# A change to a kernel

A Trainium2 kernel in raw Bass. Each change is traced through the code before it is run; then its result is given, and at the end why.

## The inputs

From the reference program:

~~~python
D_MODEL = 1024
BATCH = 1
SEQ = 512
DEPTH = 2
CHUNK = 64
N_MIXERS = 2
EPS = 1e-6
A_HEADS = 16
A_HEAD_DIM = 64
A_KV_HEADS = 2
A_GROUP = A_HEADS // A_KV_HEADS
A_WINDOW = 128
A_WINDOW_CHUNKS = A_WINDOW // CHUNK
ROPE_THETA = 500000.0
ROPE_DIM = A_HEAD_DIM // 4
A_Q_COLS = A_HEADS * A_HEAD_DIM
A_KV_COLS = A_KV_HEADS * A_HEAD_DIM
A_IN_COLS = A_Q_COLS + 2 * A_KV_COLS
R_HEADS = 4
R_QK_DIM = D_MODEL // R_HEADS
R_V_DIM = 2 * D_MODEL // R_HEADS
R_ROT_BASE = 10000.0
R_QK_COLS = R_HEADS * R_QK_DIM
R_V_COLS = R_HEADS * R_V_DIM
R_IN_COLS = 2 * R_QK_COLS + 2 * R_V_COLS
D_FF = 2816
CONV_WIDTH = 3
N_A_LAYERS = (DEPTH + 1) // 2
N_B_LAYERS = DEPTH // 2
kernel_name = "hybrid_swa_sink_retention_convffn"
_drawn_inputs = setup_inputs
def setup_inputs(seed: int = 0) -> dict:
    key = jax.random.key(seed)
    ks = jax.random.split(key, 14)
    f32 = jnp.float32
    def w(k, shape, fan_in):
        return jax.random.normal(k, shape, f32) * (fan_in ** -0.5)
    return {
        "x": jax.random.normal(ks[0], (BATCH, SEQ, D_MODEL), f32),
        "norm1_g": 1.0 + 0.02 * jax.random.normal(ks[1], (DEPTH, D_MODEL), f32),
        "norm2_g": 1.0 + 0.02 * jax.random.normal(ks[2], (DEPTH, D_MODEL), f32),
        "attn_w_qkv": w(ks[3], (N_A_LAYERS, D_MODEL, A_IN_COLS), D_MODEL),
        "attn_w_o": w(ks[4], (N_A_LAYERS, A_Q_COLS, D_MODEL), A_Q_COLS),
        "attn_q_gain": 1.0 + 0.02 * jax.random.normal(ks[5], (N_A_LAYERS, A_HEAD_DIM), f32),
        "attn_k_gain": 1.0 + 0.02 * jax.random.normal(ks[6], (N_A_LAYERS, A_HEAD_DIM), f32),
        "attn_sinks": 0.5 * jax.random.normal(ks[7], (N_A_LAYERS, A_HEADS), f32),
        "ret_w_in": w(ks[8], (N_B_LAYERS, D_MODEL, R_IN_COLS), D_MODEL),
        "ret_w_o": w(ks[9], (N_B_LAYERS, R_V_COLS, D_MODEL), R_V_COLS),
        "ffn_w_up": w(ks[10], (DEPTH, D_MODEL, 2 * D_FF), D_MODEL),
        "ffn_conv_w": w(ks[11], (DEPTH, CONV_WIDTH, 1, 2 * D_FF), CONV_WIDTH),
        "ffn_conv_b": 0.01 * jax.random.normal(ks[12], (DEPTH, 2 * D_FF), f32),
        "ffn_w_down": w(ks[13], (DEPTH, D_FF, D_MODEL), D_FF),
    }
def setup_inputs(seed=0):
    import zlib
    import numpy as np
    out = dict(_drawn_inputs(seed))
    spreads = {}
    factors = {'attn_q_gain': 8.0,
     'attn_k_gain': 8.0,
     'attn_sinks': 8.0,
     'ffn_conv_b': 4.667,
     'norm2_g': 2.923}
    for name, (base, spread) in spreads.items():
        noise = np.random.default_rng([zlib.crc32(name.encode()), seed]).standard_normal(out[name].shape)
        drawn = base * np.exp(spread * noise) if base else spread * noise
        out[name] = __import__('jax').numpy.asarray(drawn.astype(out[name].dtype))
    for name, factor in factors.items():
        out[name] = (out[name] * factor).astype(out[name].dtype)
    return out
~~~

## The kernel

This version passes the check below. Parts that the changes do not touch are left out, as marked.

~~~python
from contextlib import ExitStack
import numpy as np
import concourse.bass as bass
from concourse import mybir
F32 = mybir.dt.float32
F32R = mybir.dt.float32r
ALU = mybir.AluOpType
ACT = mybir.ActivationFunctionType
AX = mybir.AxisListType
P = 128
D = 1024
S = 512
KT = D // P
PT = S // P
EPS = 1e-6
CHUNK = 64
NCH = S // CHUNK
A_DH, A_KVH = 64, 2
A_ROT = A_DH // 4
A_SCALE = A_DH ** -0.5
ROPE_THETA = 500000.0
R_HEADS = 4
R_QK = D // R_HEADS
R_V = 2 * D // R_HEADS
R_BASE = 10000.0
RV_T = R_V // P
D_FF = 2816
FT = D_FF // P
KH = FT // 2
UW = 2048
DW = KH * P
KVC = 256
KV_ACT = 3
WARM_COLS = 256
WARM_MMS = 6
PAIR_KV = 0
PAIR_Q = 1
PAIR_WO = 3
PAIR_UP = (5, 40)
PAIR_DN = (5 + FT // 2, 40 + FT // 2)
PAIR_RET = PAIR_DN[0] + KT
assert PAIR_RET == 24 and PAIR_RET + 4 * R_HEADS == PAIR_UP[1]
C_DMAS = 6
NORM_A, NORM_F0, NORM_R, NORM_F1 = range(4)
SQ_BASE = (0, KT, 2 * KT, 3 * KT + R_HEADS * RV_T)
SQ_HEAD = 3 * KT
XE_WH, XE_WO, XE_DN0 = 0, KT, 2 * KT
XE_RO = 3 * KT
XE_DN1 = 3 * KT + R_HEADS * KT
TD_QKV = 0
TD_WO = 9
TD_UP0 = TD_WO + 12
TD_RO = TD_UP0 + FT
TD_UP1 = TD_RO + 6 * R_HEADS
ST_A, ST_F0, ST_R, ST_HEAD, ST_F1 = 0, 1, 2, 3, 3 + R_HEADS
BC_F0, BC_R, BC_HEAD, BC_F1 = 0, 1, 2, 2 + R_HEADS
def trunk(nc, xT, w_kv, w_q, w_ao, w_up0, w_dn0, w_ret, w_up1, w_dn1, gains, conv, gain_col, gain_rot, sinks,
          ident_d, rot_a, rot_r, decay, out):
    ctx = ExitStack()
    with ctx:
        def sb(name, shape, dt=F32, scope=ctx):
            return scope.enter_context(nc.sbuf_tensor(name, shape, dt))
        def sem(name):
            return ctx.enter_context(nc.semaphore(name))
# ... lines 65 to 79 left out
        rcol = sb("rcol", [P, 2, PT])
        rbc = sb("rbc", [P, 2, S])
        ps = ctx.enter_context(nc.psum_tensor("ps", [P, 8, S], F32))
# ... lines 83 to 155 left out
        w_hi_ok, w_lo_ok, w_used = sem("w_hi_ok"), sem("w_lo_ok"), sem("w_used")
        tile_done = sem("tile_done")
        h_hi_ok, h_ready = sem("h_hi_ok"), sem("h_ready")
        sq_ok, ssum_ok = sem("sq_ok"), sem("ssum_ok")
        col_done, var_ok, r_ok, bc_done, bc_ok = (sem(n) for n in ("col_done", "var_ok", "r_ok", "bc_done", "bc_ok"))
        xe_ok = sem("xe_ok")
        v_ok, ve_ok = sem("v_ok"), sem("ve_ok")
        evar_ok = sem("evar_ok")
        ksq_ok, kss_ok, kvar_ok, ks_ok, kn_ok, krot_ok = (sem(n) for n in (
# ... lines 165 to 184 left out
        def q_bank(n):
            return (4, 6, 5, 7)[n] if n < PT else 6 + n % 2
        def q_sums(eng, n):
            if n % PT < PT - 1:
                eng.wait_ge(tile_done, TD_QKV + 3 * (n // PT + 1) + n % PT + 1)
            else:
                eng.wait_ge(w_used, 2 * (n // PT + 2))
        def w_sums(eng, h, m):
            if m % 4 < 3:
                eng.wait_ge(tile_done, TD_WO + 3 * (2 * h + m // 4) + m % 4 + 1)
            else:
                eng.wait_ge(w_used, 2 * (PAIR_WO + h) + m // 4 + 1)
        def w_bank(h, m):
            return m % 4 if h else 6 + m % 2
        def score_bank(g, par):
            return 2 * (g % 2) + par
        KT_BANK, TT_BANK, PV_BANK = 2, 4, 5
        GROUPS = [(g // NCH, g % NCH) for g in range(A_KVH * NCH)]
        def kv_cols(k):
            return 1, slice(k * KVC, (k + 1) * KVC)
# ... lines 205 to 215 left out
        def _(sp):
            def load(src, pair, s, cols):
                sp.wait_ge(w_lo_ok, 2 * pair + s - 1)
                sp.dma_start(raw[:, s, 0:cols], src).then_inc(w_loaded[s], 16)
            for k in range(KT):
# ... lines 221 to 223 left out
                if k + 1 >= KV_ACT:
                    kv_load(sp, k + 1)
            sp.dma_start(raw[:, 0, 0:UW // 2], w_q[0][:, 0:UW // 2]).then_inc(q_in, 16)
            sp.dma_start(raw[:, 0, UW // 2:UW], w_q[0][:, UW // 2:UW]).then_inc(w_loaded[0], 16 * (PAIR_Q + 1))
            load(w_q[1], PAIR_Q, 1, UW)
            for s in range(2):
                load(w_q[2 + s], PAIR_Q + 1, s, UW)
            for j in range(2):
                for s in range(2):
                    load(w_ao[2 * j + s], PAIR_WO + j, s, UW)
            def rows(src, i):
                return src[bass.ds(i, 1), :, :].rearrange("o p f -> (o p) f")
            def mlp(layer, w_up, w_dn):
                with sp.Fori(0, FT // 2) as j:
                    for s in range(2):
                        load(rows(w_up, 2 * j + s), PAIR_UP[layer] + j, s, UW)
                with sp.Fori(0, KT) as j:
                    for s in range(2):
                        load(rows(w_dn, 2 * j + s), PAIR_DN[layer] + j, s, DW)
            mlp(0, w_up0, w_dn0)
            with sp.Fori(0, 4 * R_HEADS) as j:
                for s in range(2):
                    load(rows(w_ret, 2 * j + s), PAIR_RET + j, s, UW)
            mlp(1, w_up1, w_dn1)
            for m in range(KT):
                sp.wait_ge(xe_ok, XE_DN1 + m + 1)
                sp.dma_start(out[m], x[:, m, :]).then_inc(o_out, 16)
            sp.wait_ge(o_out, 16 * KT)
        @block.scalar
        def _(act):
            act.dma_start(gain[:, :, :], gains).then_inc(g_in, 16)
            for k in range(1, KV_ACT):
                kv_load(act, k)
            def split(pair, s, cols):
                act.wait_ge(w_loaded[s], 16 * (pair + 1))
                act.wait_ge(w_used, 2 * pair + s - 1)
                nc.scalar.activation(w_hi[:, s, 0:cols], raw[:, s, 0:cols], ACT.Copy).then_inc(w_hi_ok, 1)
            def hi_part(norm, m):
                nc.scalar.activation(h_hi[:, m, :], x[:, m, :], ACT.Copy,
                                     scale=gain[:, norm, m:m + 1]).then_inc(h_hi_ok, 1)
            def hi_tile(norm, m):
                hi_part(norm, m)
                square(SQ_BASE[norm], m, x[:, m, :])
            def square(base, m, src):
                n = base + m
                if not (isinstance(n, int) and n < 2):
                    act.wait_ge(ssum_ok, n - 1)
                nc.scalar.activation(sq[:, m % 2, :], src, ACT.Square).then_inc(sq_ok, 1)
            def broadcast_out(n, which, bank=7):
                act.wait_ge(bc_done, n + 1)
                nc.scalar.activation(rbc[:, which, :], ps[:, bank, :], ACT.Copy).then_inc(bc_ok, 1)
            act.wait_ge(warm_ok, 1)
            nc.scalar.activation(warm[:, :], warm[:, :], ACT.Copy)
# ... lines 277 to 292 left out
            def x_square(k):
                nc.scalar.activation(xsq[:, k, :], x[:, k, :], ACT.Square).then_inc(sq_ok, 1)
# ... lines 295 to 411 left out
            def mlp(layer, last_layer):
                up, dn = PAIR_UP[layer], PAIR_DN[layer]
                def up_pair(j, s, cols, first=False):
                    i = 2 * j + s
                    f = FT * layer + i
                    if first and s == 0:
                        broadcast_out(BC_F1 if layer else BC_F0, 0)
                    for ab in range(2):
                        act.wait_ge(u_ok, 2 * f + ab + 1)
                        c = cvec[:, layer, bass.ds(i, 1), 4 * ab + 2:4 * ab + 4].rearrange("p o f -> p (o f)")
                        nc.scalar.activation(y[:, ab, :], u[:, ab, 2:S + 2], ACT.Identity,
                                             scale=c[:, 0:1], bias=c[:, 1:2]).then_inc(yb_ok, 1)
                    split(up + j + 1, s, cols)
                    act.wait_ge(y_ok, 2 * f + 1)
                    nc.scalar.activation(y[:, 0, :], y[:, 0, :], ACT.Gelu).then_inc(ge_ok, 1)
                    act.wait_ge(gp_ok, f + 1)
                    nc.scalar.activation(g_hi[:, bass.ds(i, 1), :].rearrange("p o f -> p (o f)"), gp[:, :],
                                         ACT.Copy).then_inc(ghi_ok, 1)
                for s in range(2):
                    up_pair(0, s, UW, first=True)
                with act.Fori(1, FT // 2 - 1) as j:
                    for s in range(2):
                        up_pair(j, s, UW)
                for s in range(2):
                    up_pair(FT // 2 - 1, s, DW)
                def down(m, e, cols):
                    if cols:
                        split(dn + m + 1, 0, cols)
                    if not last_layer:
                        act.wait_ge(ssum_ok, SQ_BASE[NORM_R] + m - 1)
                        act.wait_ge(xe_ok, XE_DN0 + m + 1)
                        gv = gain[:, NORM_R, bass.ds(m, 1)]
                        nc.scalar.activation(h_hi[:, bass.ds(m, 1), :].rearrange("p o f -> p (o f)"),
                                             x[:, bass.ds(m, 1), :].rearrange("p o f -> p (o f)"), ACT.Copy,
                                             scale=gv).then_inc(h_hi_ok, 1)
                        nc.scalar.activation(sq[:, e, :], x[:, bass.ds(m, 1), :].rearrange("p o f -> p (o f)"),
                                             ACT.Square).then_inc(sq_ok, 1)
                    if cols:
                        split(dn + m + 1, 1, cols)
                with act.Fori(0, KT // 2 - 1) as j:
                    for e in range(2):
                        down(2 * j + e, e, DW)
                down(KT - 2, 0, DW)
                down(KT - 1, 1, 0 if last_layer else UW)
            mlp(0, False)
            def qkvg(h, first):
                p0 = PAIR_RET if first else PAIR_RET + 4 * h - 1
                pv = PAIR_RET + 1 if first else p0 + 2
                split(p0 + 1, 0, UW)
                rotated(h, 0)
                split(p0 + 1, 1, UW)
                rotated(h, 1)
                if not first:
                    for s in range(2):
                        split(p0 + 2, s, UW)
                split(pv + 1, 0, UW)
                act.wait_ge(w_used, 2 * pv + 2)
                for t in range(PT):
                    nc.scalar.activation(v_hi[:, t, :], ps[:, 4 + t, :], ACT.Copy,
                                         scale=rcol[:, 0, t:t + 1]).then_inc(vhi_ok, 1)
                split(pv + 1, 1, UW)
                for t in range(PT):
                    w = S - t * P
                    act.wait_ge(pf_ok, 4 * h + t + 1)
                    nc.scalar.activation(p_hi[:, t, 0:w], pf[:, t % 2, 0:w], ACT.Copy).then_inc(phi_ok, 1)
                for m in range(2):
                    gate(h, m)
                split(pv + 2, 0, UW)
                for m in range(RV_T):
                    act.wait_ge(o_done, 4 * h + m + 1)
                    square(SQ_HEAD + 4 * h, m, ps[:, m, :])
                gate(h, 2)
                broadcast_out(BC_HEAD + h, 1, bank=5)
                for m in range(2):
                    out_hi(h, m)
                gate(h, 3)
                for m in range(2, RV_T):
                    out_hi(h, m)
                split(pv + 2, 1, UW)
            def gate(h, m):
                act.wait_ge(gx_ok, 4 * h + m + 1)
                nc.scalar.activation(sg[:, m, :], sg[:, m, :], ACT.Silu).then_inc(sg_ok, 1)
            def out_hi(h, m):
                act.wait_ge(ot_ok, 4 * h + m + 1)
                nc.scalar.activation(o_hi[:, m, :], sg[:, m, :], ACT.Copy).then_inc(ohi_ok, 1)
            def rotated(h, s):
                for i in range(2):
                    act.wait_ge(rot_ok, 4 * h + 2 * s + i + 1)
                    nc.scalar.activation(qk_hi[:, 2 * s + i, :], rt[:, 2 * i, :], ACT.Copy).then_inc(qhi_ok, 1)
            act.wait_ge(w_used, 2 * PAIR_RET)
            act.dma_start(tab, rot_r).then_inc(r_in, 16)
            act.dma_start(dec[:, :, :], decay).then_inc(r_in, 16)
            broadcast_out(BC_R, 0)
            qkvg(0, True)
            with act.Fori(1, R_HEADS) as h:
                qkvg(h, False)
            for m in range(KT):
                act.wait_ge(xe_ok, XE_RO + KT * (R_HEADS - 1) + m + 1)
                hi_part(NORM_F1, m)
                square(SQ_BASE[NORM_F1], m, x[:, m, :])
# ... lines 512 to 516 left out
        def _(dve):
            def split(pair, s, cols):
                dve.wait_ge(w_hi_ok, 2 * pair + s + 1)
                nc.vector.tensor_tensor(w_lo[:, s, 0:cols], raw[:, s, 0:cols], w_hi[:, s, 0:cols].bitcast(F32),
                                        ALU.subtract).then_inc(w_lo_ok, 1)
            def lo_tile(norm, m, xm, hm, lm, g):
                dve.wait_ge(h_hi_ok, KT * norm + m + 1)
                nc.vector.scalar_tensor_tensor(lm, xm, g, hm.bitcast(F32), ALU.mult,
                                               ALU.subtract).then_inc(h_ready, 1)
            def lo_static(norm, m):
                lo_tile(norm, m, x[:, m, :], h_hi[:, m, :], h_lo[:, m, :], gain[:, norm, m:m + 1])
            def variance(n, which, width, bank=6):
                dve.wait_ge(col_done, n + 1)
                nc.vector.tensor_scalar(var[:, which, :], ps[:, bank, 0:PT], 1.0 / width, EPS, ALU.mult,
                                        ALU.add).then_inc(var_ok, 1)
            def add_tile(m, bank):
                nc.vector.tensor_tensor(x[:, m, :], ps[:, bank, :], x[:, m, :], ALU.add).then_inc(xe_ok, 1)
# ... lines 534 to 557 left out
            def x_variance():
                variance(ST_A, 0, D, bank=5)
                dve.wait_ge(var_ok, ST_A + 1)
                nc.vector.tensor_scalar(evar[:, :], var[:, 0, :], EPS, None, ALU.mult).then_inc(evar_ok, 1)
# ... lines 562 to 628 left out
            def add_half(h, m):
                w_sums(dve, h, m)
                add_tile(m, w_bank(h, m))
# ... lines 632 to 736 left out
            def mlp(layer, last_layer):
                up, dn = PAIR_UP[layer], PAIR_DN[layer]
                td = (TD_UP0, TD_UP1)[layer]
                def up_pair(j, s, cols, first=False):
                    i = 2 * j + s
                    f = FT * layer + i
                    c = cvec[:, layer, bass.ds(i, 1), :].rearrange("p o f -> p (o f)")
                    if first and s == 0:
                        variance(ST_F1 if layer else ST_F0, 0, D)
                        dve.wait_ge(cst, 4 + layer)
                        dve.wait_ge(bc_ok, (BC_F1 if layer else BC_F0) + 1)
                    dve.wait_ge(tile_done, td + i + 1)
                    nc.vector.tensor_tensor(u[:, 0, 2:S + 2], ps[:, 2 * s, :], rbc[:, 0, :], ALU.mult).then_inc(u_ok, 1)
                    dve.wait_ge(w_used, 2 * (up + j) + s + 1)
                    nc.vector.tensor_tensor(u[:, 1, 2:S + 2], ps[:, 2 * s + 1, :], rbc[:, 0, :],
                                            ALU.mult).then_inc(u_ok, 1)
                    for ab in range(2):
                        dve.wait_ge(yb_ok, 2 * f + ab + 1)
                        nc.vector.scalar_tensor_tensor(y[:, ab, :], u[:, ab, 1:S + 1], c[:, 4 * ab + 1:4 * ab + 2],
                                                       y[:, ab, :], ALU.mult, ALU.add).then_inc(y1_ok, 1)
                    for ab in range(2):
                        dve.wait_ge(y1_ok, 2 * f + ab + 1)
                        nc.vector.scalar_tensor_tensor(y[:, ab, :], u[:, ab, 0:S], c[:, 4 * ab:4 * ab + 1],
                                                       y[:, ab, :], ALU.mult, ALU.add).then_inc(y_ok, 1)
                    split(up + j + 1, s, cols)
                    dve.wait_ge(ge_ok, f + 1)
                    dve.wait_ge(y_ok, 2 * f + 2)
                    nc.vector.tensor_tensor(gp[:, :], y[:, 0, :], y[:, 1, :], ALU.mult).then_inc(gp_ok, 1)
                    dve.wait_ge(ghi_ok, f + 1)
                    gi = (slice(None), bass.ds(i, 1), slice(None))
                    nc.vector.tensor_tensor(g_lo[gi].rearrange("p o f -> p (o f)"), gp[:, :],
                                            g_hi[gi].rearrange("p o f -> p (o f)").bitcast(F32),
                                            ALU.subtract).then_inc(glo_ok, 1)
                for s in range(2):
                    up_pair(0, s, UW, first=True)
                with dve.Fori(1, FT // 2 - 1) as j:
                    for s in range(2):
                        up_pair(j, s, UW)
                for s in range(2):
                    up_pair(FT // 2 - 1, s, DW)
                def down(m, e, cols):
                    if cols:
                        split(dn + m + 1, 0, cols)
                    dve.wait_ge(w_used, 2 * (dn + m) + 2)
                    xm = x[:, bass.ds(m, 1), :].rearrange("p o f -> p (o f)")
                    nc.vector.tensor_tensor(xm, ps[:, 4 + e, :], xm, ALU.add).then_inc(xe_ok, 1)
                    if not last_layer:
                        lo_tile(NORM_R, m, xm, h_hi[:, bass.ds(m, 1), :].rearrange("p o f -> p (o f)"),
                                h_lo[:, bass.ds(m, 1), :].rearrange("p o f -> p (o f)"),
                                gain[:, NORM_R, bass.ds(m, 1)])
                    if cols:
                        split(dn + m + 1, 1, cols)
                with dve.Fori(0, KT // 2 - 1) as j:
                    for e in range(2):
                        down(2 * j + e, e, DW)
                down(KT - 2, 0, DW)
                down(KT - 1, 1, 0 if last_layer else UW)
            mlp(0, False)
            def rotary(p, s, h, first=False):
                dve.wait_ge(w_used, 2 * p + s + 1)
                if first:
                    dve.wait_ge(csr_ok, 2)
                if s == 1:
                    dve.wait_ge(qlo_ok, 4 * h + 2)
                a, b = ps[:, 4 + 2 * s, :], ps[:, 5 + 2 * s, :]
                nc.vector.tensor_tensor(rt[:, 0, :], a, csr[:, 0, :], ALU.mult)
                nc.vector.tensor_tensor(rt[:, 1, :], b, csr[:, 1, :], ALU.mult).then_inc(rt_ok, 1)
                nc.vector.tensor_tensor(rt[:, 2, :], b, csr[:, 0, :], ALU.mult)
                nc.vector.tensor_tensor(rt[:, 3, :], a, csr[:, 1, :], ALU.mult).then_inc(rt_ok, 1)
            def rotated_lo(h, s):
                for i in range(2):
                    n = 2 * s + i
                    dve.wait_ge(qhi_ok, 4 * h + n + 1)
                    nc.vector.tensor_tensor(qk_lo[:, n, :], rt[:, 2 * i, :], qk_hi[:, n, :].bitcast(F32),
                                            ALU.subtract).then_inc(qlo_ok, 1)
            def qkvg(h, first):
                p0 = PAIR_RET if first else PAIR_RET + 4 * h - 1
                pv = PAIR_RET + 1 if first else p0 + 2
                rotary(p0, 0, h, first)
# ... lines 816 to 832 left out
                def p_lo_part(t):
                    dve.wait_ge(phi_ok, 4 * h + t + 1)
                    nc.vector.tensor_tensor(p_lo[:, t, 0:S - t * P], pf[:, t % 2, 0:S - t * P],
                                            p_hi[:, t, 0:S - t * P].bitcast(F32), ALU.subtract).then_inc(plo_ok, 1)
# ... lines 837 to 846 left out
                def gate_in(m):
                    nc.vector.tensor_tensor(sg[:, m, :], ps[:, 4 + m, :], rbc[:, 0, :], ALU.mult).then_inc(gx_ok, 1)
                def normalised(m):
                    dve.wait_ge(sq_ok, SQ_HEAD + 4 * h + m + 1)
                    nc.vector.tensor_tensor(rt[:, m, :], ps[:, m, :], rbc[:, 1, :], ALU.mult).then_inc(on_ok, 1)
                def gated(m):
                    dve.wait_ge(sg_ok, 4 * h + m + 1)
                    dve.wait_ge(on_ok, 4 * h + m + 1)
                    nc.vector.tensor_tensor(sg[:, m, :], rt[:, m, :], sg[:, m, :], ALU.mult).then_inc(ot_ok, 1)
                def o_lo_part(m):
                    dve.wait_ge(ohi_ok, 4 * h + m + 1)
                    nc.vector.tensor_tensor(o_lo[:, m, :], sg[:, m, :], o_hi[:, m, :].bitcast(F32),
                                            ALU.subtract).then_inc(olo_ok, 1)
                dve.wait_ge(w_used, 2 * (pv + 1) + 1)
                for m in range(2):
                    gate_in(m)
                split(pv + 2, 0, UW)
                variance(ST_HEAD + h, 1, R_V, bank=4)
                dve.wait_ge(g_done, h + 1)
                gate_in(2)
                dve.wait_ge(bc_ok, BC_HEAD + h + 1)
                for m in range(2):
                    normalised(m)
                    gated(m)
                o_lo_part(0)
                dve.wait_ge(w_used, 2 * (pv + 1) + 2)
                gate_in(3)
                o_lo_part(1)
                normalised(2)
                gated(2)
                normalised(3)
                gated(3)
                o_lo_part(2)
                o_lo_part(3)
                split(pv + 2, 1, UW)
            def add_head(h, s, e, p):
                if e < 3:
                    dve.wait_ge(tile_done, TD_RO + 6 * h + 3 * s + e + 1)
                else:
                    dve.wait_ge(w_used, 2 * p + s + 1)
                add_tile(4 * s + e, e)
            def add_square(base, m):
# ... lines 889 to 894 left out
            dve.wait_ge(r_in, 32)
            variance(ST_R, 0, D)
            qkvg(0, True)
            with dve.Fori(1, R_HEADS) as h:
                qkvg(h, False)
            for m in range(KT):
                add_head(R_HEADS - 1, m // 4, m % 4, PAIR_UP[1] - 1)
                if m >= 1:
                    lo_static(NORM_F1, m - 1)
# ... lines 904 to 912 left out
        def _(pool):
            steps = [0]
            def step(ins):
                steps[0] += 1
                ins.then_inc(pool_step, 1)
                pool.wait_ge(pool_step, steps[0])
# ... lines 919 to 938 left out
            def add_squares(base, tiles):
                for m in range(tiles):
                    add_square(base, m)
            def inv_root(n, which):
                pool.wait_ge(var_ok, n + 1)
                nc.gpsimd.tensor_tensor(rcol[:, which, :], var[:, which, :], mhalf[:, 0:PT],
                                        ALU.pow).then_inc(r_ok, 1)
# ... lines 946 to 970 left out
            def q_root(n):
                pool.wait_ge(qvar_ok, n + 1)
                nc.gpsimd.tensor_tensor(qs[:, n % 2, :], qvar[:, n % 2, :], mhalf[:, 0:8], ALU.pow).then_inc(qs_ok, 1)
# ... lines 974 to 1038 left out
            add_squares(SQ_BASE[NORM_F0], KT)
            pool.wait_ge(w_used, 2 * PAIR_UP[0])
            nc.gpsimd.memset(u[:, :, 0:2], 0.0).then_inc(cst, 1)
            inv_root(ST_F0, 0)
            add_squares(SQ_BASE[NORM_R], KT)
            inv_root(ST_R, 0)
            pool.wait_ge(r_in, 32)
            pool.wait_ge(bc_ok, BC_R + 1)
            for i in range(2):
                nc.gpsimd.tensor_tensor(csr[:, i, :], tab[:, i, :], rbc[:, 0, :], ALU.mult).then_inc(csr_ok, 1)
            def qkvg(h, first):
                for s in range(2):
                    for i, op in ((0, ALU.subtract), (1, ALU.add)):
                        pool.wait_ge(rt_ok, 4 * h + 2 * s + i + 1)
                        nc.gpsimd.tensor_tensor(rt[:, 2 * i, :], rt[:, 2 * i, :], rt[:, 2 * i + 1, :],
                                                op).then_inc(rot_ok, 1)
                add_squares(SQ_HEAD + 4 * h, RV_T)
                inv_root(ST_HEAD + h, 1)
# ... lines 1057 to 1063 left out
        def _(pe):
            def mm3(dst, st, mv, start, stop):
                nc.tensor.matmul(dst, st[0], mv[0], start=start, stop=False)
                nc.tensor.matmul(dst, st[0], mv[1], start=False, stop=False)
                return nc.tensor.matmul(dst, st[1], mv[0], start=False, stop=stop)
            def weights(s, c0, c1):
                return w_hi[:, s, c0:c1], w_lo[:, s, c0:c1]
            def hidden(k, c0=0, c1=S):
                return h_hi[:, k, c0:c1], h_lo[:, k, c0:c1]
            def unit(pair, s):
                pe.wait_ge(w_lo_ok, 2 * pair + s + 1)
            def columns(n, squares, bank=6):
                pe.wait_ge(ssum_ok, squares)
                for t in range(PT):
                    last = nc.tensor.matmul(ps[:, bank, t:t + 1], ssum[:, t * P:(t + 1) * P], ones[:, :],
                                            start=True, stop=True)
                last.then_inc(col_done, 1)
            def broadcast(n, which, bank=7):
                pe.wait_ge(r_ok, n + 1)
                for t in range(PT):
                    last = nc.tensor.matmul(ps[:, bank, t * P:(t + 1) * P],
                                            rcol[:, which, t:t + 1].to_broadcast([P, P]), ident[:, :],
                                            start=True, stop=True)
                last.then_inc(bc_done, 1)
            pe.wait_ge(zero_ok, 1)
            for _ in range(WARM_MMS):
# ... lines 1090 to 1111 left out
            def q_part(cb, t, s):
                for half in range(2):
                    q_half(cb, t, s, half)
# ... lines 1115 to 1185 left out
            def w_part(h, m):
                for half in range(2):
                    w_half(h, m, half)
# ... lines 1189 to 1296 left out
            def mlp(layer):
                up, dn = PAIR_UP[layer], PAIR_DN[layer]
                norm = (NORM_F0, NORM_F1)[layer]
                def up_pair(j, s, first=False):
                    f = FT * layer + 2 * j + s
                    unit(up + j, s)
                    for ab in range(2):
                        if not first:
                            pe.wait_ge(u_ok, 2 * f - 3 + ab)
                        elif layer == 0:
                            pe.wait_ge(xe_ok, XE_WO + 5 + 2 * s + ab)
                        else:
                            pe.wait_ge(xe_ok, XE_RO + KT * R_HEADS - 3 + 2 * s + ab)
                        for k in range(KT):
                            if first and s == 0 and ab == 0:
                                pe.wait_ge(h_ready, KT * norm + k + 1)
                            c = (ab * KT + k) * P
                            last = mm3(ps[:, 2 * s + ab, :], weights(s, c, c + P), hidden(k), k == 0, k == KT - 1)
                            if first and s == 1 and ab == 0 and k == 3:
                                broadcast(ST_F1 if layer else ST_F0, 0)
                        last.then_inc(w_used if ab else tile_done, 1)
                        if first and s == 0 and ab == 1:
                            columns(ST_F1 if layer else ST_F0, SQ_BASE[norm] + KT)
                for s in range(2):
                    up_pair(0, s, first=True)
                with pe.Fori(1, FT // 2) as j:
                    for s in range(2):
                        up_pair(j, s)
                xe = (XE_DN0, XE_DN1)[layer]
                def down(m, e, wait_g=False):
                    if not (isinstance(m, int) and m < 2):
                        pe.wait_ge(xe_ok, xe + m - 1)
                    for s in range(2):
                        unit(dn + m, s)
                        for k11 in range(KH):
                            k = KH * s + k11
                            if wait_g and (k11 == 0 or k >= FT - 2):
                                pe.wait_ge(glo_ok, FT * layer + (KH if s == 0 else max(k + 1, FT - 2)))
                            last = mm3(ps[:, 4 + e, :], weights(s, k11 * P, (k11 + 1) * P),
                                       (g_hi[:, k, :], g_lo[:, k, :]), k == 0, k == FT - 1)
                        last.then_inc(w_used, 1)
                for e in range(2):
                    down(e, e, wait_g=(e == 0))
                with pe.Fori(1, KT // 2) as j:
                    for e in range(2):
                        down(2 * j + e, e)
            mlp(0)
            def qkvg(h, first):
                p0 = PAIR_RET if first else PAIR_RET + 4 * h - 1
                for s in range(2):
                    unit(p0, s)
                    for e in range(2):
                        if not first:
                            pe.wait_ge(gx_ok, 4 * (h - 1) + 2 * s + e + 1)
                            if s == 0 and e == 0:
                                pe.wait_ge(var_ok, ST_HEAD + h)
                            if s == 0 and e == 1:
                                pe.wait_ge(bc_ok, BC_HEAD + h)
                        elif s == 0:
                            pe.wait_ge(xe_ok, XE_DN0 + 7 + e)
                        if first and s == 1 and e == 1:
                            pe.wait_ge(bc_ok, BC_R + 1)
                        for k in range(KT):
                            if first and s == 0 and e == 0:
                                pe.wait_ge(h_ready, KT * NORM_R + k + 1)
                            last = mm3(ps[:, 4 + 2 * s + e, :], weights(s, (e * KT + k) * P, (e * KT + k + 1) * P),
                                       hidden(k), k == 0, k == KT - 1)
                        if e == 1:
                            last.then_inc(w_used, 1)
                        if first and s == 0 and e == 0:
                            columns(ST_R, SQ_BASE[NORM_R] + KT)
                        if first and s == 0 and e == 1:
                            broadcast(ST_R, 0)
                if not first:
                    project(h - 1, p0 + 1)
                pv = PAIR_RET + 1 if first else p0 + 2
# ... lines 1373 to 1391 left out
                def gate_part(m, first_k, last_k):
                    for k in range(first_k, last_k):
                        c = (m % 2 * KT + k) * P
                        done = mm3(ps[:, 4 + m, :], weights(m // 2, c, c + P), hidden(k), k == 0, k == KT - 1)
                    return done
# ... lines 1397 to 1411 left out
                pe.wait_ge(gx_ok, 4 * h + 2)
                columns(ST_HEAD + h, SQ_HEAD + 4 * (h + 1), bank=4)
                gate_part(2, 6, KT).then_inc(g_done, 1)
                gate_part(3, 0, 1)
                broadcast(ST_HEAD + h, 1, bank=5)
                gate_part(3, 1, KT).then_inc(w_used, 1)
            def project(h, p):
                def part(s, e, first_k, last_k):
                    for k in range(first_k, last_k):
                        if s == 0 and e == 0:
                            pe.wait_ge(olo_ok, 4 * h + k + 1)
                        c = (e * RV_T + k) * P
                        done = mm3(ps[:, e, :], weights(s, c, c + P), (o_hi[:, k, :], o_lo[:, k, :]),
                                   k == 0, k == RV_T - 1)
                    return done
                unit(p, 0)
                for e in range(4):
                    pe.wait_ge(on_ok, 4 * h + e + 1)
                    part(0, e, 0, 2)
                for e in range(4):
                    part(0, e, 2, RV_T).then_inc(w_used if e == 3 else tile_done, 1)
                unit(p, 1)
                for e in range(4):
                    pe.wait_ge(xe_ok, XE_RO + KT * h + e + 1)
                    part(1, e, 0, RV_T).then_inc(w_used if e == 3 else tile_done, 1)
            qkvg(0, True)
            with pe.Fori(1, R_HEADS) as h:
                qkvg(h, False)
            project(R_HEADS - 1, PAIR_UP[1] - 1)
            mlp(1)
def _tables():
    def angles(base, rot, half):
        inv = (np.float64(np.float32(base)) ** (-np.arange(half) * 2.0 / rot)).astype(np.float32)
        return (np.arange(S, dtype=np.float32)[:, None] * inv[None, :]).astype(np.float64)
    half = A_ROT // 2
    a = angles(ROPE_THETA, A_ROT, half)
    cos, sin = np.cos(a), np.sin(a)
    rot_a = np.stack([np.concatenate([cos, cos], 1), np.concatenate([-sin, sin], 1)])
    rot_a = rot_a.reshape(2, PT, P, A_ROT).transpose(2, 0, 1, 3).astype(np.float32)
    b = angles(R_BASE, R_QK, R_QK // 2)
    rot_r = np.stack([np.cos(b).T, np.sin(b).T], 1).astype(np.float32)
    lg = np.log1p(-np.power(2.0, -5.0 - np.arange(R_HEADS)))
    key, query = np.arange(P)[:, None, None], np.arange(S)[None, None, :]
    decay = np.exp(lg[None, :, None] * np.abs(query - key)) * (query // CHUNK >= key // CHUNK) * R_QK ** -0.5
    return np.eye(P, dtype=np.float32), rot_a, rot_r, decay.astype(np.float32)
def kernel(x, norm1_g, norm2_g, attn_w_qkv, attn_w_o, attn_q_gain, attn_k_gain, attn_sinks,
# ... lines 1458 to 1460 left out
    A = np.asarray
# ... lines 1462 to 1464 left out
    def moving(w, cols):
        return w.reshape(2, 4, P, cols).transpose(0, 2, 1, 3).reshape(2, P, 4 * cols)
    def stationary(w, kt, per):
        n = w.shape[1] // P
        return w.reshape(kt, P, n // per, per, P).transpose(2, 1, 3, 0, 4).reshape(n // per, P, per * kt * P)
# ... lines 1470 to 1474 left out
    for layer in range(2):
# ... lines 1476 to 1505 left out
    nc = bacc.Bacc("TRN2", target_bir_lowering=False, num_devices=1)
    args = [nc.dram_tensor(f"in_{n}", a.shape, F32, kind="ExternalInput").ap() for n, a in arrays.items()]
    out = nc.dram_tensor("out", (KT, P, S), F32, kind="ExternalOutput").ap()
    names = list(arrays)
    by = dict(zip(names, args))
    trunk(nc, by["xT"], by["w_kv"], by["w_q"], by["w_ao"], by["w_up0"], by["w_dn0"], by["w_ret"], by["w_up1"],
          by["w_dn1"], by["gains"], by["conv"], by["gain_col"], by["gain_rot"], by["sinks"], by["ident"],
          by["rot_a"], by["rot_r"], by["decay"], out)
    r = run_bass_kernel_spmd(nc, [{f"in_{n}": a for n, a in arrays.items()}], core_ids=[0])
    got = r.results[0]["out"]
    return np.ascontiguousarray(got.reshape(D, S).T).reshape(1, S, D)
~~~

## The check

Each version is built for the chip and then run in the instruction-level simulator with its race detector on. The run must end, and the outputs must be finite and agree with the reference within bounds. A version can fail by a data race, a semaphore race, a deadlock, NaN or inf, wrong values, a read of memory that it has not written, or a refusal by the build. The simulator fills memory that was never written with NaN and refuses most reads of bytes that still belong to an earlier tile. The race detector takes semaphore waits and drains, with what follows from them, as order. Queue order serves between TensorE's matmuls and transposes, except in the row-tile case below; on another engine it does not order a compute instruction's write after an earlier compute instruction's read, whatever the distance. It also counts as data races, when nothing orders them, two engines on one PSUM bank and 32-partition quadrant, reads included; two matmuls from different row tiles of one tiling mode into one bank and quadrant; and two Pool instructions in which different Q7 cores both read or both write the same 16 partitions, the cores being counted from each operand's start partition. A wait on an engine's compute instruction covers its earlier compute instructions. Most reads of SBUF or PSUM bytes last written under another tensor's name are refused, padding included.

## Change 1, to the kernel above

~~~diff
--- before.py
+++ after.py
@@ -53,9 +53,9 @@
 TD_RO = TD_UP0 + FT
 TD_UP1 = TD_RO + 6 * R_HEADS
 ST_A, ST_F0, ST_R, ST_HEAD, ST_F1 = 0, 1, 2, 3, 3 + R_HEADS
-BC_F0, BC_R, BC_HEAD, BC_F1 = 0, 1, 2, 2 + R_HEADS
+ROW_F0, ROW_R, ROW_HEAD, ROW_F1 = 0, 1, 2, 1 + R_HEADS
 def trunk(nc, xT, w_kv, w_q, w_ao, w_up0, w_dn0, w_ret, w_up1, w_dn1, gains, conv, gain_col, gain_rot, sinks,
-          ident_d, rot_a, rot_r, decay, out):
+          ident_d, rot_a, rot_r, decay, root_row, out):
     ctx = ExitStack()
     with ctx:
         def sb(name, shape, dt=F32, scope=ctx):
@@ -158,6 +158,7 @@
         h_hi_ok, h_ready = sem("h_hi_ok"), sem("h_ready")
         sq_ok, ssum_ok = sem("sq_ok"), sem("ssum_ok")
         col_done, var_ok, r_ok, bc_done, bc_ok = (sem(n) for n in ("col_done", "var_ok", "r_ok", "bc_done", "bc_ok"))
+        row_out, row_in = sem("row_out"), sem("row_in")
         xe_ok = sem("xe_ok")
         v_ok, ve_ok = sem("v_ok"), sem("ve_ok")
         evar_ok = sem("evar_ok")
@@ -233,17 +234,37 @@
                     load(w_ao[2 * j + s], PAIR_WO + j, s, UW)
             def rows(src, i):
                 return src[bass.ds(i, 1), :, :].rearrange("o p f -> (o p) f")
+            def spread(n, row, which):
+                sp.wait_ge(r_ok, n + 1)
+                sp.dma_start(root_row.rearrange("(t p) -> p t", p=P), rcol[:, which, :],
+                             allow_slow_non_contiguous=True).then_inc(row_out, 16)
+                sp.wait_ge(row_out, 16 * row + 16)
+                sp.dma_start(rbc[:, which, :], root_row.unsqueeze(0).to_broadcast([P, S])).then_inc(row_in, 16)
             def mlp(layer, w_up, w_dn):
-                with sp.Fori(0, FT // 2) as j:
+                for j in range(2):
+                    for s in range(2):
+                        load(w_up[2 * j + s], PAIR_UP[layer] + j, s, UW)
+                spread(ST_F1 if layer else ST_F0, ROW_F1 if layer else ROW_F0, 0)
+                with sp.Fori(2, FT // 2) as j:
                     for s in range(2):
                         load(rows(w_up, 2 * j + s), PAIR_UP[layer] + j, s, UW)
                 with sp.Fori(0, KT) as j:
                     for s in range(2):
                         load(rows(w_dn, 2 * j + s), PAIR_DN[layer] + j, s, DW)
             mlp(0, w_up0, w_dn0)
-            with sp.Fori(0, 4 * R_HEADS) as j:
+            for j in range(2):
                 for s in range(2):
-                    load(rows(w_ret, 2 * j + s), PAIR_RET + j, s, UW)
+                    load(w_ret[2 * j + s], PAIR_RET + j, s, UW)
+            spread(ST_R, ROW_R, 0)
+            for j in range(2, 4):
+                for s in range(2):
+                    load(w_ret[2 * j + s], PAIR_RET + j, s, UW)
+            with sp.Fori(0, R_HEADS - 1) as h:
+                for i in range(4):
+                    for s in range(2):
+                        load(rows(w_ret, 8 * h + 2 * (4 + i) + s), PAIR_RET + 4 * h + 4 + i, s, UW)
+                        if i == 1 and s == 0:
+                            spread(ST_HEAD + h, ROW_HEAD + h, 1)
             mlp(1, w_up1, w_dn1)
             for m in range(KT):
                 sp.wait_ge(xe_ok, XE_DN1 + m + 1)
@@ -269,8 +290,8 @@
                 if not (isinstance(n, int) and n < 2):
                     act.wait_ge(ssum_ok, n - 1)
                 nc.scalar.activation(sq[:, m % 2, :], src, ACT.Square).then_inc(sq_ok, 1)
-            def broadcast_out(n, which, bank=7):
-                act.wait_ge(bc_done, n + 1)
+            def broadcast_out(which, bank):
+                act.wait_ge(bc_done, 1)
                 nc.scalar.activation(rbc[:, which, :], ps[:, bank, :], ACT.Copy).then_inc(bc_ok, 1)
             act.wait_ge(warm_ok, 1)
             nc.scalar.activation(warm[:, :], warm[:, :], ACT.Copy)
@@ -415,13 +436,14 @@
                     i = 2 * j + s
                     f = FT * layer + i
                     if first and s == 0:
-                        broadcast_out(BC_F1 if layer else BC_F0, 0)
+                        split(up + j + 1, s, cols)
                     for ab in range(2):
                         act.wait_ge(u_ok, 2 * f + ab + 1)
                         c = cvec[:, layer, bass.ds(i, 1), 4 * ab + 2:4 * ab + 4].rearrange("p o f -> p (o f)")
                         nc.scalar.activation(y[:, ab, :], u[:, ab, 2:S + 2], ACT.Identity,
                                              scale=c[:, 0:1], bias=c[:, 1:2]).then_inc(yb_ok, 1)
-                    split(up + j + 1, s, cols)
+                    if not (first and s == 0):
+                        split(up + j + 1, s, cols)
                     act.wait_ge(y_ok, 2 * f + 1)
                     nc.scalar.activation(y[:, 0, :], y[:, 0, :], ACT.Gelu).then_inc(ge_ok, 1)
                     act.wait_ge(gp_ok, f + 1)
@@ -454,7 +476,7 @@
                 down(KT - 2, 0, DW)
                 down(KT - 1, 1, 0 if last_layer else UW)
             mlp(0, False)
-            def qkvg(h, first):
+            def qkvg(h, first, last=False):
                 p0 = PAIR_RET if first else PAIR_RET + 4 * h - 1
                 pv = PAIR_RET + 1 if first else p0 + 2
                 split(p0 + 1, 0, UW)
@@ -481,13 +503,19 @@
                     act.wait_ge(o_done, 4 * h + m + 1)
                     square(SQ_HEAD + 4 * h, m, ps[:, m, :])
                 gate(h, 2)
-                broadcast_out(BC_HEAD + h, 1, bank=5)
-                for m in range(2):
-                    out_hi(h, m)
-                gate(h, 3)
-                for m in range(2, RV_T):
-                    out_hi(h, m)
-                split(pv + 2, 1, UW)
+                if last:
+                    broadcast_out(1, bank=5)
+                    for m in range(2):
+                        out_hi(h, m)
+                    gate(h, 3)
+                    for m in range(2, RV_T):
+                        out_hi(h, m)
+                    split(pv + 2, 1, UW)
+                else:
+                    split(pv + 2, 1, UW)
+                    gate(h, 3)
+                    for m in range(RV_T):
+                        out_hi(h, m)
             def gate(h, m):
                 act.wait_ge(gx_ok, 4 * h + m + 1)
                 nc.scalar.activation(sg[:, m, :], sg[:, m, :], ACT.Silu).then_inc(sg_ok, 1)
@@ -501,10 +529,10 @@
             act.wait_ge(w_used, 2 * PAIR_RET)
             act.dma_start(tab, rot_r).then_inc(r_in, 16)
             act.dma_start(dec[:, :, :], decay).then_inc(r_in, 16)
-            broadcast_out(BC_R, 0)
             qkvg(0, True)
-            with act.Fori(1, R_HEADS) as h:
+            with act.Fori(1, R_HEADS - 1) as h:
                 qkvg(h, False)
+            qkvg(R_HEADS - 1, False, True)
             for m in range(KT):
                 act.wait_ge(xe_ok, XE_RO + KT * (R_HEADS - 1) + m + 1)
                 hi_part(NORM_F1, m)
@@ -743,8 +771,9 @@
                     c = cvec[:, layer, bass.ds(i, 1), :].rearrange("p o f -> p (o f)")
                     if first and s == 0:
                         variance(ST_F1 if layer else ST_F0, 0, D)
+                        split(up + j + 1, s, cols)
                         dve.wait_ge(cst, 4 + layer)
-                        dve.wait_ge(bc_ok, (BC_F1 if layer else BC_F0) + 1)
+                        dve.wait_ge(row_in, 16 * (ROW_F1 if layer else ROW_F0) + 16)
                     dve.wait_ge(tile_done, td + i + 1)
                     nc.vector.tensor_tensor(u[:, 0, 2:S + 2], ps[:, 2 * s, :], rbc[:, 0, :], ALU.mult).then_inc(u_ok, 1)
                     dve.wait_ge(w_used, 2 * (up + j) + s + 1)
@@ -758,7 +787,8 @@
                         dve.wait_ge(y1_ok, 2 * f + ab + 1)
                         nc.vector.scalar_tensor_tensor(y[:, ab, :], u[:, ab, 0:S], c[:, 4 * ab:4 * ab + 1],
                                                        y[:, ab, :], ALU.mult, ALU.add).then_inc(y_ok, 1)
-                    split(up + j + 1, s, cols)
+                    if not (first and s == 0):
+                        split(up + j + 1, s, cols)
                     dve.wait_ge(ge_ok, f + 1)
                     dve.wait_ge(y_ok, 2 * f + 2)
                     nc.vector.tensor_tensor(gp[:, :], y[:, 0, :], y[:, 1, :], ALU.mult).then_inc(gp_ok, 1)
@@ -809,7 +839,7 @@
                     dve.wait_ge(qhi_ok, 4 * h + n + 1)
                     nc.vector.tensor_tensor(qk_lo[:, n, :], rt[:, 2 * i, :], qk_hi[:, n, :].bitcast(F32),
                                             ALU.subtract).then_inc(qlo_ok, 1)
-            def qkvg(h, first):
+            def qkvg(h, first, last=False):
                 p0 = PAIR_RET if first else PAIR_RET + 4 * h - 1
                 pv = PAIR_RET + 1 if first else p0 + 2
                 rotary(p0, 0, h, first)
@@ -864,21 +894,38 @@
                 variance(ST_HEAD + h, 1, R_V, bank=4)
                 dve.wait_ge(g_done, h + 1)
                 gate_in(2)
-                dve.wait_ge(bc_ok, BC_HEAD + h + 1)
-                for m in range(2):
-                    normalised(m)
-                    gated(m)
-                o_lo_part(0)
-                dve.wait_ge(w_used, 2 * (pv + 1) + 2)
-                gate_in(3)
-                o_lo_part(1)
-                normalised(2)
-                gated(2)
-                normalised(3)
-                gated(3)
-                o_lo_part(2)
-                o_lo_part(3)
-                split(pv + 2, 1, UW)
+                if last:
+                    dve.wait_ge(bc_ok, 1)
+                    for m in range(2):
+                        normalised(m)
+                        gated(m)
+                    o_lo_part(0)
+                    dve.wait_ge(w_used, 2 * (pv + 1) + 2)
+                    gate_in(3)
+                    o_lo_part(1)
+                    for m in range(2, RV_T):
+                        normalised(m)
+                        gated(m)
+                    o_lo_part(2)
+                    o_lo_part(3)
+                    split(pv + 2, 1, UW)
+                else:
+                    dve.wait_ge(w_used, 2 * (pv + 1) + 2)
+                    gate_in(3)
+                    dve.wait_ge(row_in, 16 * (ROW_HEAD + h) + 16)
+                    normalised(0)
+                    gated(0)
+                    split(pv + 2, 1, UW)
+                    normalised(1)
+                    gated(1)
+                    o_lo_part(0)
+                    normalised(2)
+                    gated(2)
+                    o_lo_part(1)
+                    normalised(3)
+                    gated(3)
+                    o_lo_part(2)
+                    o_lo_part(3)
             def add_head(h, s, e, p):
                 if e < 3:
                     dve.wait_ge(tile_done, TD_RO + 6 * h + 3 * s + e + 1)
@@ -895,8 +942,9 @@
             dve.wait_ge(r_in, 32)
             variance(ST_R, 0, D)
             qkvg(0, True)
-            with dve.Fori(1, R_HEADS) as h:
+            with dve.Fori(1, R_HEADS - 1) as h:
                 qkvg(h, False)
+            qkvg(R_HEADS - 1, False, True)
             for m in range(KT):
                 add_head(R_HEADS - 1, m // 4, m % 4, PAIR_UP[1] - 1)
                 if m >= 1:
@@ -1043,7 +1091,7 @@
             add_squares(SQ_BASE[NORM_R], KT)
             inv_root(ST_R, 0)
             pool.wait_ge(r_in, 32)
-            pool.wait_ge(bc_ok, BC_R + 1)
+            pool.wait_ge(row_in, 16 * ROW_R + 16)
             for i in range(2):
                 nc.gpsimd.tensor_tensor(csr[:, i, :], tab[:, i, :], rbc[:, 0, :], ALU.mult).then_inc(csr_ok, 1)
             def qkvg(h, first):
@@ -1078,7 +1126,7 @@
                     last = nc.tensor.matmul(ps[:, bank, t:t + 1], ssum[:, t * P:(t + 1) * P], ones[:, :],
                                             start=True, stop=True)
                 last.then_inc(col_done, 1)
-            def broadcast(n, which, bank=7):
+            def broadcast(n, which, bank):
                 pe.wait_ge(r_ok, n + 1)
                 for t in range(PT):
                     last = nc.tensor.matmul(ps[:, bank, t * P:(t + 1) * P],
@@ -1312,8 +1360,6 @@
                                 pe.wait_ge(h_ready, KT * norm + k + 1)
                             c = (ab * KT + k) * P
                             last = mm3(ps[:, 2 * s + ab, :], weights(s, c, c + P), hidden(k), k == 0, k == KT - 1)
-                            if first and s == 1 and ab == 0 and k == 3:
-                                broadcast(ST_F1 if layer else ST_F0, 0)
                         last.then_inc(w_used if ab else tile_done, 1)
                         if first and s == 0 and ab == 1:
                             columns(ST_F1 if layer else ST_F0, SQ_BASE[norm] + KT)
@@ -1341,7 +1387,7 @@
                     for e in range(2):
                         down(2 * j + e, e)
             mlp(0)
-            def qkvg(h, first):
+            def qkvg(h, first, last=False):
                 p0 = PAIR_RET if first else PAIR_RET + 4 * h - 1
                 for s in range(2):
                     unit(p0, s)
@@ -1350,12 +1396,8 @@
                             pe.wait_ge(gx_ok, 4 * (h - 1) + 2 * s + e + 1)
                             if s == 0 and e == 0:
                                 pe.wait_ge(var_ok, ST_HEAD + h)
-                            if s == 0 and e == 1:
-                                pe.wait_ge(bc_ok, BC_HEAD + h)
                         elif s == 0:
                             pe.wait_ge(xe_ok, XE_DN0 + 7 + e)
-                        if first and s == 1 and e == 1:
-                            pe.wait_ge(bc_ok, BC_R + 1)
                         for k in range(KT):
                             if first and s == 0 and e == 0:
                                 pe.wait_ge(h_ready, KT * NORM_R + k + 1)
@@ -1365,8 +1407,6 @@
                             last.then_inc(w_used, 1)
                         if first and s == 0 and e == 0:
                             columns(ST_R, SQ_BASE[NORM_R] + KT)
-                        if first and s == 0 and e == 1:
-                            broadcast(ST_R, 0)
                 if not first:
                     project(h - 1, p0 + 1)
                 pv = PAIR_RET + 1 if first else p0 + 2
@@ -1412,9 +1452,12 @@
                 pe.wait_ge(gx_ok, 4 * h + 2)
                 columns(ST_HEAD + h, SQ_HEAD + 4 * (h + 1), bank=4)
                 gate_part(2, 6, KT).then_inc(g_done, 1)
-                gate_part(3, 0, 1)
-                broadcast(ST_HEAD + h, 1, bank=5)
-                gate_part(3, 1, KT).then_inc(w_used, 1)
+                if last:
+                    gate_part(3, 0, 1)
+                    broadcast(ST_HEAD + h, 1, bank=5)
+                    gate_part(3, 1, KT).then_inc(w_used, 1)
+                else:
+                    gate_part(3, 0, KT).then_inc(w_used, 1)
             def project(h, p):
                 def part(s, e, first_k, last_k):
                     for k in range(first_k, last_k):
@@ -1435,8 +1478,9 @@
                     pe.wait_ge(xe_ok, XE_RO + KT * h + e + 1)
                     part(1, e, 0, RV_T).then_inc(w_used if e == 3 else tile_done, 1)
             qkvg(0, True)
-            with pe.Fori(1, R_HEADS) as h:
+            with pe.Fori(1, R_HEADS - 1) as h:
                 qkvg(h, False)
+            qkvg(R_HEADS - 1, False, True)
             project(R_HEADS - 1, PAIR_UP[1] - 1)
             mlp(1)
 def _tables():
@@ -1506,11 +1550,12 @@
     nc = bacc.Bacc("TRN2", target_bir_lowering=False, num_devices=1)
     args = [nc.dram_tensor(f"in_{n}", a.shape, F32, kind="ExternalInput").ap() for n, a in arrays.items()]
     out = nc.dram_tensor("out", (KT, P, S), F32, kind="ExternalOutput").ap()
+    root_row = nc.dram_tensor("root_row", (S,), F32, kind="Internal").ap()
     names = list(arrays)
     by = dict(zip(names, args))
     trunk(nc, by["xT"], by["w_kv"], by["w_q"], by["w_ao"], by["w_up0"], by["w_dn0"], by["w_ret"], by["w_up1"],
           by["w_dn1"], by["gains"], by["conv"], by["gain_col"], by["gain_rot"], by["sinks"], by["ident"],
-          by["rot_a"], by["rot_r"], by["decay"], out)
+          by["rot_a"], by["rot_r"], by["decay"], root_row, out)
     r = run_bass_kernel_spmd(nc, [{f"in_{n}": a for n, a in arrays.items()}], core_ids=[0])
     got = r.results[0]["out"]
     return np.ascontiguousarray(got.reshape(D, S).T).reshape(1, S, D)
~~~

### Trace

1. The diff, in order.
   - Constants: BC_* becomes ROW_F0, ROW_R, ROW_HEAD, ROW_F1 = 0, 1, 2, 5. A DRAM row `root_row` and semaphores row_out and row_in are new.
   - SP: `spread` stores rcol[:, which] to root_row and broadcasts it into rbc[:, which]. It sits after two pairs of each up phase, after two pairs of w_ret, and inside a loop over heads 0..2 at `i == 1 and s == 0`.
   - ACT: the broadcast_out calls go, except in the last head. The first up split and split(pv + 2, 1) move.
   - DVE: row_in waits replace bc_ok waits. split(pv + 2, 1) follows gated(0) in heads that are not last.
   - Pool: csr waits on row_in.
   - PE: broadcasts through bank 7 (mlp, ST_R) go, and bank 5 is kept for the last head only. The waits on bc_ok go, and so do the r_ok waits inside `broadcast`.
   - Host: root_row is Internal, with 512 fp32.

2. Is the DRAM row legal and written before it is read? `root_row.rearrange("(t p) -> p t", p=P)` gives [128, 4], as rcol[:, which, :] does. The broadcast read has shape [128, 512], with the repeat on the source. The Trainium skill's DMA page says a later DMA is ordered after an earlier one only by its completion semaphore. `sp.wait_ge(row_out, 16 * row + 16)` stands between the two, with values 16, 32, 48 and so on up to 96 for row 5. The count is right.

3. Can the next store, or Pool's next inv_root, overwrite root_row or rcol while the earlier pair of DMAs still reads?
   - F0 to R: DVE waits row_in 16 before its u products, and ST_R's variance is later on DVE. Its var_ok leads to Pool's r_ok and then to SP.
   - R to head 0: Pool itself waits row_in 32 before its later inv_root.
   - Head to head: DVE waits row_in 48 + 16h, and the next variance comes after it.
   
   These chains also cover rbc[:, 1], whose readers `normalised` precede the next variance. Closed.

4. Does the first up phase still advance? SP loads pair 6 at w_lo_ok 11 and 12, which pair 5's splits give, then spreads. ACT's split(6, 0) needs w_used 11, from PE's pair 5 slot 0. DVE runs variance and split(6, 0), then waits row_in 16. PE does slot 1 into banks 2 and 3 without waiting on DVE's products. SP needs only r_ok for ST_F0. Nothing circular here.

5. Which waits went with the removed PE blocks in mlp? `broadcast(ST_F0, 0)` held r_ok and wrote bank 7. `columns` still writes bank 6, the up tiles use banks 0..3 and the down tiles use banks 4 and 5. The next bank 6 write is columns(ST_R). By then PE has waited on u_ok counts, which follow the variance on DVE. This removal is covered.

6. The same question for ST_R. In `qkvg(0, True)` on PE, s = 0, e = 0 writes bank 4, and then `columns(ST_R, ...)` writes bank 6, columns 0..3. DVE reads these in `variance(ST_R, 0, D)`, whose default is bank=6. Next, s = 0, e = 1 writes bank 5. Before, `broadcast(ST_R, 0)` followed and held `pe.wait_ge(r_ok, n + 1)`. That root comes from Pool after var_ok, hence after DVE's read. The block is now gone. Next comes s = 1, e = 0, with destination `ps[:, 4 + 2 * s + e, :]` = bank 6.

7. Does another wait before that matmul cover the read?
   - `unit(24, 1)` waits w_lo_ok 50. DVE gives this in mlp(0)'s `down(KT - 1, 1, UW)` through `split(dn + m + 1, 1, cols)`, with dn 16 and m 7. `variance(ST_R, 0, D)` comes later on DVE.
   - h_ready 8 * NORM_R + 8 and xe_ok 16 + 8 come from the same down steps, also earlier.
   - `elif s == 0` gives no wait for s = 1.
   - ssum_ok, in columns, comes from Pool ahead of inv_root.
   - The old bc_ok wait stood at e = 1 only, and it is gone too.
   
   So PE's start=True write into bank 6 has no order against DVE's read of ps[:, 6, 0:4]. The Trainium skill's PSUM page treats two engines on one bank and quadrant as a hazard that needs a semaphore. The 24 matmuls into bank 5 give time but no order. DVE also waits `r_in` 32, so its read can be late. This is a data race on every run for a detector that goes by waits.

8. Does the head loop on SP advance? For head 0, DVE has pv = 25. `split(pv + 2, 0, UW)` is pair 27 slot 0, leaving w_lo_ok at 55. Then come variance, gate_in(2), gate_in(3) and `dve.wait_ge(row_in, 48)`, and only after gated(0) comes split(27, 1), giving 56. SP has loaded pairs up to 27 and enters its loop at h = 0. load(28, 0) needs 2 * 28 - 1 = 55 and is met. load(28, 1) needs 2 * 28 + 1 - 1 = 56. load(29, 0) needs 57. Only after that does spread(ST_HEAD, 2, 1) come.

9. Can 56 arrive otherwise? w_lo_ok counts the splits in order. Splits of later pairs wait for w_hi_ok counts above the one for split(27, 1), and they stand behind the row_in wait on DVE. The lines left out of DVE's qkvg lie before this point. SP therefore waits for DVE's split, DVE waits for row_in 48, and row_in 48 needs SP past load(29, 0). This is a cycle at head 0 on every schedule. For h = 1 the values are 63 and 64, the same shape.

10. The last head: broadcast(ST_HEAD + 3) in bank 5 follows gx_ok 4h + 2, so gate_in(1) has read bank 5. bc_done and bc_ok each reach 1 once. ACT's write of rbc[:, 1] follows head 2's readers through var_ok, r_ok and bc_done. mlp(1)'s columns reuse bank 6 after head 3, whose values and gates were read before. No further fault in the printed lines.

11. Two faults stand, and neither depends on timing. The bank 6 conflict occurs in the retention's first query and key pair, when PE writes over the column sums that DVE's ST_R variance reads. The cycle between SP's load(28, 1) and DVE's row_in wait occurs later, at the end of head 0. A detector that reports at the access meets the bank 6 race first. If races were reported only after a completed run, the hang would show instead. The forecast is a data race, with deadlock the main alternative.

Verdict before the run: it fails with a data race (chance of passing: 2 in 100).

### Result

The version failed with a data race.

~~~text
PsumBankConflict: PSUM bank conflict (core 0): DVE READ(ps) and the earlier PE WRITE(ps) both use PSUM bank 6, partitions 0-31, and nothing orders them: the earlier instruction is PE instruction #2331 and engine DVE is only synchronized with PE instructions through #2306.
Prior Instruction I-4745 :  PE Matmult wait:S[w_lo_ok]>=50 out=[dt.float32@ps_set+3072:[[4096, 128], [1, 512]]] in=[dt.float32r@h_hi_set:[[4096, 128], [1, 512]], dt.float32r@w_hi_set+2048:[[4096, 128], [1, 128]]] start_tensor_calc=True stop_tensor_calc=False tile_size=(128, 128) tile_position=(0, 0) 
Current Instruction I-2220 : DVE TensorScalarPtr wait:S[col_done]>=3 out=[dt.float32@var_set:[[8, 128], [1, 4]]] in=[dt.float32@ps_set+3072:[[4096, 128], [1, 4]], 0.0009765625, 0.000001] op0=AluOpType.mult reverse0=False op1=AluOpType.add reverse1=False apply_transpose=False is_tensor_scalar_addr=False is_scalar_tensor_tensor=False is_tensor_tensor_scan=False negate_second_output=False  update:S[var_ok]++1
~~~

## Trying a fix

Steps 6 and 7 found it: offset 3072 is bank 6, `w_lo_ok` 50 is `unit(24, 1)`, `col_done` 3 is the ST_R variance. PE must wait for `var_ok` 3 before that overwrite. The cycle in steps 8 and 9 needs `spread` before `load(28, 1)`.

~~~diff
--- before.py
+++ after.py
@@ -264,5 +264,5 @@
                     for s in range(2):
                         load(rows(w_ret, 8 * h + 2 * (4 + i) + s), PAIR_RET + 4 * h + 4 + i, s, UW)
-                        if i == 1 and s == 0:
+                        if i == 0 and s == 0:
                             spread(ST_HEAD + h, ROW_HEAD + h, 1)
             mlp(1, w_up1, w_dn1)
@@ -1399,4 +1399,6 @@
                         elif s == 0:
                             pe.wait_ge(xe_ok, XE_DN0 + 7 + e)
+                        elif e == 0:
+                            pe.wait_ge(var_ok, ST_R + 1)
                         for k in range(KT):
                             if first and s == 0 and e == 0:
~~~

`var_ok` 3 follows DVE's bank 6 read and needs only `r_in` and `col_done`, both available before PE's s = 1 matmuls. SP now needs `w_lo_ok` 55, 63 and 71 before its head spreads; `split(pv + 2, 0)` supplies each before the row wait. Row counts, and readers of `root_row` and `rbc`, stay ordered. The remaining risk is an order that left-out lines drew from the removed broadcasts, so a pass is likely. Chance of passing: 85 in 100.

The patched version failed with a data race.

~~~text
PsumBankConflict: PSUM bank conflict (core 0): Activation READ(ps) and the earlier PE WRITE(ps) both use PSUM bank 5, partitions 0-31, and nothing orders them: the earlier instruction is PE instruction #4021 and engine Activation is only synchronized with PE instructions through #4014. Two engines may not access one 2048-byte PSUM bank within the same 32-partition quadrant at the same time, reads included and whether or not their bytes overlap (here partitions 0-127 on PE and 0-127 on Activation): the bank is one single-ported RAM per partition and the hardware does not arbitrate. On trn2 the NEFF runs to completion and NRT reports TRAINIUM_NC_ERROR_TYPE_PSUM_COLLISION (NRT_EXEC_COMPLETED_WITH_ERR, code 1004), a colliding read can return corrupted data and a colliding Activation or DVE write is mostly dropped; measured for every pairing of a PE write, an Activation read or write and a DVE read or write in one block, clean across quadrants and across banks. Order the two with a semaphore wait, or put them on different banks. (neuron-cc's scheduler fences such pairs, in a pass concours
~~~

### A second try, on top of the first

The run passed the bank 6 access and the head spreads, so both first faults are gone; another one they hid now shows. The message, cut at its end, names Activation's bank 5 read: `broadcast_out(1, bank=5)`. Activation is synchronized through #4014, likely the `g_done` matmul reached through `gx_ok`. Three gate and four broadcast matmuls later is #4021. In PE's `qkvg`, `last = mm3(...)` overwrites the new parameter `last`, so `if last:` holds in every head. Heads 0 to 2 then raise `bc_done` to 3, and Activation's wait for 1 in head 3 counts head 0's broadcast. The flag needs its own name; renaming the flag rather than the matmul also spares left-out lines. ACT's printed code does not rebind it, and DVE passing head 0 shows its flag false there.

~~~diff
--- before.py
+++ after.py
@@ -1388,5 +1388,5 @@
                         down(2 * j + e, e)
             mlp(0)
-            def qkvg(h, first, last=False):
+            def qkvg(h, first, final=False):
                 p0 = PAIR_RET if first else PAIR_RET + 4 * h - 1
                 for s in range(2):
@@ -1455,5 +1455,5 @@
                 columns(ST_HEAD + h, SQ_HEAD + 4 * (h + 1), bank=4)
                 gate_part(2, 6, KT).then_inc(g_done, 1)
-                if last:
+                if final:
                     gate_part(3, 0, 1)
                     broadcast(ST_HEAD + h, 1, bank=5)
~~~

Only head 3 now broadcasts, so `bc_done` 1 marks its last matmul and orders Activation's read. Heads 0 to 2 lose PE's accidental `r_ok` wait, but `var_ok`, `gx_ok` and `on_ok` still guard the next writes to banks 4 to 7 and 0 to 3. The second feed-forward phase has not been reached; its row count 96 and its loads through `w_lo_ok` 82 look right, though splits of pair 40 lie in left-out lines. A pass is likely. Chance of passing: 88 in 100.

The patched version passed the check.

The pass bears out the cure: the `var_ok` wait comes from the reading DVE instruction, and `bc_done` now counts only head 3's broadcast (not run on a chip). The moved `spread` breaks the cycle by recount, though no run tested that hunk alone. The first try's remaining risk, "an order that left-out lines drew", missed the rebinding, which stands in printed lines.

## Why change 1 failed

By the Trainium skill's PSUM page, two engines on one bank and quadrant need a semaphore between them. For bank 6 the removed `broadcast(ST_R, 0)` supplied it: its `r_ok` wait follows `var_ok` through Pool.

The second rule is that a wait for at least a count orders a reader only behind the increments that can first make up that count. Before the change `broadcast_out` waited for n + 1, one count for each broadcast, and PE's `qkvg` had no flag that its own matmul results could overwrite.

A chip can be harmed. A late DVE read takes projection values instead of sums of squares, an early Activation read takes bank 5 before the broadcast is complete (once the cycle of steps 8 and 9, which stops the changed kernel at head 0, is gone), and an overlap raises `PSUM_COLLISION` and spoils data. How often this happens was not run.

The trace in hindsight. The forecast was right about the first run, and steps 6 and 7 decided it.

The second run showed a fault that the trace missed. Step 10, "bc_done and bc_ok each reach 1 once", is false for `bc_done`: with PE's flag overwritten, all four heads broadcast and it reaches 4. "No further fault in the printed lines" in step 10 and "Two faults stand" in step 11 are therefore false, and so is "bank 5 is kept for the last head only" in step 1. The `r_ok` waits that step 1 lists as gone went only with the bank 7 broadcasts; each head's broadcast kept its own. In step 10 the link through `bc_done` did not hold either, though ACT's write of rbc[:, 1] still follows head 2's readers through `gx_ok`, on which gate(h, 2) waits.

The cycle of steps 8 and 9 recounts correctly. The patched version lacks it, since `i == 0` puts the spread after load(28, 0). No run showed the hang itself.

To carry over. When a PE block is removed, list each wait inside it and find the next matmul into every bank another engine still reads. When a flag parameter is added to a function, check that its body does not assign the same name.
